# A change to a kernel

A Trainium2 kernel in raw Bass. Each change is traced through the code before it is run; then its result is given, and at the end why.

## The inputs

From the reference program:

~~~python
D_MODEL = 2048
BATCH = 1
SEQ = 128
DEPTH = 1
DEC_BATCH = 1
DEC_SEQ = 256
PAST_LEN = 128
GRID_W = 64
D_MIX = D_MODEL
D_A = D_MIX // 2
D_B = D_MIX - D_A
HEAD_A = 64
H_A = D_A // HEAD_A
CHUNK = 128
H_B = 8
HEAD_B = D_B // H_B
LORA_W = 64
LORA_A = 64
N_SHIFT = 4 * D_A + 2 * LORA_W + 2 * LORA_A
P_IN = N_SHIFT + 2 * D_B
PK_HEADS = 8
D_KEY = 256
HALF_KEY = D_KEY // 2
N_KEYS = 128
N_EXPERTS = N_KEYS * N_KEYS
TOPK = 16
TOKEN_BLOCK = 128
EPS = 1e-6
GN_EPS = 64e-5
kernel_name = "hybrid_rwkv7_chunkgmlp_peer_diffusion_step"
F32 = jnp.float32
_drawn_inputs = setup_inputs
def setup_inputs(seed: int = 0) -> dict:
    key = jax.random.key(seed)
    ks = jax.random.split(key, 40)
    nrm = lambda i, shape, s: jax.random.normal(ks[i], shape, F32) * s
    D = D_MODEL
    return {
        'x_prompt': nrm(0, (BATCH, SEQ, D), 1.0),
        'x_sample': nrm(1, (DEC_BATCH, DEC_SEQ, D), 1.0),
        'c': nrm(2, (DEC_BATCH, D), 1.0),
        'state_fwd': nrm(3, (DEC_BATCH, DEPTH, H_A, HEAD_A, HEAD_A), 0.5),
        'state_bwd': nrm(4, (DEC_BATCH, DEPTH, H_A, HEAD_A, HEAD_A), 0.5),
        'c_ctx': nrm(5, (D,), 1.0),
        'w_ada': nrm(6, (DEPTH, D, 6 * D), 0.5 * D ** -0.5),
        'b_ada': nrm(7, (DEPTH, 6 * D), 0.02),
        'g_pre1': 1.0 + nrm(8, (DEPTH, D), 0.02),
        'g_post1': 1.0 + nrm(9, (DEPTH, D), 0.02),
        'g_pre2': 1.0 + nrm(10, (DEPTH, D), 0.02),
        'g_post2': 1.0 + nrm(11, (DEPTH, D), 0.02),
        'w_in': nrm(12, (DEPTH, D, P_IN), D ** -0.5),
        'mu_shift': jax.random.uniform(ks[13], (DEPTH, N_SHIFT), F32),
        'w0': nrm(14, (DEPTH, 2, D_A), 0.5),
        'w2': nrm(15, (DEPTH, 2, LORA_W, D_A), 0.1),
        'a0': nrm(16, (DEPTH, 2, D_A), 0.3),
        'a2': nrm(17, (DEPTH, 2, LORA_A, D_A), 0.5 * LORA_A ** -0.5),
        'k_k': 0.85 + nrm(18, (DEPTH, D_A), 0.05),
        'k_a': 1.0 + nrm(19, (DEPTH, D_A), 0.05),
        'r_k': nrm(20, (DEPTH, H_A, HEAD_A), 0.1),
        'ln_x_w': 1.0 + nrm(21, (DEPTH, D_A), 0.02),
        'ln_x_b': nrm(22, (DEPTH, D_A), 0.02),
        'ln_v_w': 1.0 + nrm(23, (DEPTH, D_B), 0.02),
        'ln_v_b': nrm(24, (DEPTH, D_B), 0.02),
        'w_s': nrm(25, (DEPTH, H_B, CHUNK, CHUNK), CHUNK ** -0.5),
        'b_s': 1.0 + nrm(26, (DEPTH, H_B, CHUNK), 0.02),
        'w_out': nrm(27, (DEPTH, D_MIX, D), D_MIX ** -0.5),
        'w_query': nrm(28, (DEPTH, D, PK_HEADS * D_KEY), D ** -0.5),
        'sub_keys': nrm(29, (DEPTH, 2, PK_HEADS, N_KEYS, HALF_KEY), HALF_KEY ** -0.5),
        'expert_u': nrm(30, (DEPTH, N_EXPERTS, D), D ** -0.5),
        'expert_v': nrm(31, (DEPTH, N_EXPERTS, D), D ** -0.5),
    }
def setup_inputs(seed=0):
    import zlib
    import numpy as np
    out = dict(_drawn_inputs(seed))
    spreads = {}
    factors = {'state_fwd': 4.32,
     'state_bwd': 3.625,
     'g_post2': 8.0,
     'ln_x_w': 3.137,
     'ln_x_b': 3.403,
     'ln_v_w': 3.161,
     'ln_v_b': 3.412,
     'b_s': 3.206}
    for name, (base, spread) in spreads.items():
        noise = np.random.default_rng([zlib.crc32(name.encode()), seed]).standard_normal(out[name].shape)
        drawn = base * np.exp(spread * noise) if base else spread * noise
        out[name] = jnp.asarray(drawn.astype(out[name].dtype))
    for name, factor in factors.items():
        out[name] = (out[name] * factor).astype(out[name].dtype)
    return out
~~~

## The kernel

This version passes the check below. Parts that the changes do not touch are left out, as marked.

~~~python
from contextlib import ExitStack
import numpy as np
import concourse.bass as bass
from concourse import mybir
F32 = mybir.dt.float32
F32R = mybir.dt.float32r
U32 = mybir.dt.uint32
I32 = mybir.dt.int32
ALU = mybir.AluOpType
ACT = mybir.ActivationFunctionType
AX = mybir.AxisListType
P = 128
# ... lines 13 to 15 left out
T = CTX + LAT
TILES = T // P
# ... lines 18 to 20 left out
DB = D - DA
HEAD = 64
PAIRS = DA // P
NSHIFT = (4 * DA + 256) // P
NIN = NSHIFT + 2 * DB // P
HB = DB // P
# ... lines 27 to 29 left out
SLOTS = PKH * TOPK
EXP_HALF = float(np.exp(-0.5))
EPS = 1e-6
GN_EPS = 64e-5
RING = 2
CREDIT = 8
NEG = -3.0e38
Z_R, Z_K, Z_V, Z_G, Z_LW, Z_LA, Z_U, Z_VG = 0, 8, 16, 24, 32, 33, 34, 42
# ... lines 38 to 63 left out
COLS = {}
# ... lines 65 to 68 left out
    COLS[_name] = (_n, _w)
    _n += _w
NCOLS = _n
class Tally:
    def __init__(self, sem, start=0):
        self.sem, self.v = sem, start
class Chain:
    def __init__(self, eng, tally, it=None, per=0):
        self.eng, self.t, self.it, self.per, self.n = eng, tally, it, per, 0
    def at(self, n):
        v = self.t.v + n
        return v if self.it is None else self.it * self.per + v
    def done(self, ins):
        ins.then_inc(self.t.sem, 1)
        self.n += 1
        return self.n
    def wait(self, n=None):
        self.eng.wait_ge(self.t.sem, self.at(self.n if n is None else n))
    def link(self, ins):
        self.done(ins)
        self.wait()
    def close(self, passes=1):
        assert self.it is None or self.n == self.per, (self.n, self.per)
        self.t.v += self.n * passes
        self.n = 0
class Signal:
    def __init__(self, tally, per):
        self.t, self.per, self.n = tally, per, 0
    def inc(self, ins):
        ins.then_inc(self.t.sem, 1)
        self.n += 1
        return self.n
    def wait(self, eng, it, n):
        assert 1 <= n <= self.per, (n, self.per)
        eng.wait_ge(self.t.sem, it * self.per + self.t.v + n)
    def close(self, passes):
        assert self.n % self.per == 0, (self.n, self.per)
        self.t.v += self.per * passes
        self.n = 0
def build_program(nc, x_t, c_t, cols_in, tables_in, spread_in, w_ada, w_in, w2a2, w_s, b_s, state_t, w_out, w_query,
                  keys_t, expert_u, expert_v, u_rows, y_out, state_out):
    ctx = ExitStack()
    def sem(name, start=0):
        return Tally(ctx.enter_context(nc.semaphore(name)), start)
    def sb(stack, name, shape, dt=F32):
        return stack.enter_context(nc.sbuf_tensor(name, shape, dt))
    with ctx:
        ps = ctx.enter_context(nc.psum_tensor("ps", [P, 8, 512], F32))
        x = sb(ctx, "x", [P, KD, T])
        cols = sb(ctx, "cols", [P, NCOLS])
# ... lines 119 to 123 left out
        def table(name):
            n = TABLE_NAMES.index(name)
            return tab[:, n, :] if n < NTAB else scan_tab[:, n - NTAB, :]
# ... lines 127 to 132 left out
        loads = sem("loads")
# ... lines 134 to 146 left out
        act_to_dve = sem("act_to_dve")
# ... lines 148 to 151 left out
        class Stream:
# ... lines 153 to 156 left out
            def split(self, it, n, before=0):
                m = len(self.lows)
                t = self.lows[n % m]
                return t.sem, it * (self.per // m) + (t.v + n // m + 1 - before // m)
            def first(self, sp, weights):
# ... lines 162 to 177 left out
            def low(self, eng, it, n, ops=nc.vector):
                hi, lo = self.parts[n % len(self.parts)]
                eng.wait_ge(hi_ready.sem, it * self.per + hi_ready.v + n + 1)
                ops.tensor_tensor(lo, self.raw[n % len(self.raw)], hi.bitcast(F32), ALU.subtract
                                  ).then_inc(self.lows[n % len(self.lows)].sem, 1)
            def product(self, pe, it, n, bank, input_block=None):
                hi, lo = self.parts[n % len(self.parts)]
                pe.wait_ge(*self.split(it, n))
                pe.wait_ge(bank_free.sem, it * self.per + bank_free.v + n + 1 - RING)
# ... lines 187 to 203 left out
            def two_drains(self, eng, parts, split, drains):
                first, both = parts[0] // RING, (parts[0] + parts[1]) // RING
                for start, end, drain in ((0, first, drains[0]), (first, both - 1, drains[1])):
# ... lines 207 to 250 left out
        class Modulate:
# ... lines 252 to 255 left out
            def vector(self, dve, split, scaled=False):
                dst = self.dst
                def low(k):
                    dve.wait_ge(act_to_dve.sem, act_to_dve.v + k + 1)
                    nc.vector.tensor_tensor(hlo[:, k, :], dst[:, k, :], hhi[:, k, :].bitcast(F32),
                                            ALU.subtract).then_inc(dve_to_pe.sem, 1)
                def context(k):
                    dve.wait_ge(dve_to_act.sem, dve_to_act.v + k + 1)
                    nc.vector.tensor_scalar(dst[:, k, 0:CTX], dst[:, k, 0:CTX], mod[:, self.scale_at + k, 0:1],
                                            mod[:, self.shift_at + k, 0:1], ALU.mult, ALU.add).then_inc(ctx_modulated.sem, 1)
# ... lines 266 to 277 left out
            def scalar(self, act, split, scaled=False):
                dst = self.dst
                ch = Chain(act, act_chain)
                for k in range(KD):
                    act.wait_ge(dve_to_act.sem, dve_to_act.v + k + 1)
                    ch.done(nc.scalar.activation(dst[:, k, CTX:T], dst[:, k, CTX:T], ACT.Identity,
                                                 bias=mod[:, self.shift_at + k, 1:2], scale=mod[:, self.scale_at + k, 1:2]))
                    ch.wait()
                    act.wait_ge(ctx_modulated.sem, ctx_modulated.v + k + 1)
                    nc.scalar.activation(hhi[:, k, :], dst[:, k, :], ACT.Copy).then_inc(act_to_dve.sem, 1)
# ... lines 288 to 294 left out
        with ExitStack() as s_scope, nc.Block() as block:
# ... lines 296 to 318 left out
            def _(sp):
# ... lines 320 to 322 left out
                for n in range(ADA_FRONT):
                    if n == 2:
                        sp.dma_start(cols[:, :], cols_in).then_inc(cols_in_.sem, 16)
# ... lines 326 to 330 left out
                sp.dma_start(scan_tab[:, :, :], tables_in[:, NTAB:]).then_inc(loads.sem, 16)
                st.load(sp, NIN, w_in, start=1)
                sp.wait_ge(loads.sem, 16)
# ... lines 334 to 365 left out
            def _(act):
# ... lines 367 to 374 left out
                for n in range(ADA_FRONT):
# ... lines 376 to 379 left out
                    if n == 3:
                        act.wait_ge(pe_to_act.sem, 1)
                        nc.scalar.activation(rstd[:, :], ps[:, 7, 0:T], ACT.Sqrt, bias=eps[:, 0:1]).then_inc(act_to_dve.sem, 1)
# ... lines 383 to 404 left out
            def _(dve):
# ... lines 406 to 417 left out
                dve.wait_ge(act_to_dve.sem, 1)
# ... lines 419 to 429 left out
                def drain_shift(it, u):
# ... lines 431 to 446 left out
                    nc.vector.scalar_tensor_tensor(out=zl, in0=near[:, CTX:T], scalar=mu1[:, 2, bass.ds(j, 1)], in1=zl,
                                                   op0=ALU.mult, op1=ALU.add).then_inc(shifted.sem, 1)
# ... lines 449 to 461 left out
        c32_ready, ada_kept = sem("c32_ready"), sem("ada_kept")
        g_scope = ExitStack()
# ... lines 464 to 472 stand in the diff
            vt = sb(c_scope, "vt", [P, RING, T])
            norm = sb(c_scope, "norm", [P, PAIRS, T])
            squared, squares_sum, root_ready, inverse_ready = sem("squared"), sem("squares_sum"), sem("root_ready"), sem("inverse_ready")
# ... lines 476 to 487 stand in the diff
            def _(pe):
                for j in range(HB):
                    last = pe.matmul(ps[:, 0, 0:T], table("mean_db"), vz[:, j, :], start=(j == 0), stop=(j == HB - 1))
# ... lines 491 to 500 left out
                pe.wait_ge(loads.sem, loads.v + 48)
# ... lines 502 to 509 left out
                def over_heads(j):
                    if j == 0:
                        pe.wait_ge(inverse_ready.sem, 1)
                    if j >= RING:
                        pe.wait_ge(heads_scaled.sem, j - RING + 1)
                    pe.matmul(ps[:, 6 + j % RING, 0:T], spread[:, j * P:(j + 1) * P], inv[:, :], start=True, stop=True
                              ).then_inc(inverse_spread.sem, 1)
                def mix(j):
# ... lines 518 to 538 stand in the diff
                    act.wait_ge(dve_to_act.sem, dve_to_act.v + c + 1)
# ... lines 540 to 543 left out
                nc.scalar.activation(rstd[:, :], ps[:, 1, 0:T], ACT.Sqrt, bias=eps[:, 0:1]).then_inc(act_to_dve.sem, 1)
                def affine(j):
# ... lines 546 to 548 left out
                    nc.scalar.activation(vn[:, j % RING, :], vz[:, j, :], ACT.Identity, bias=col("ln_v_b", j), scale=col("ln_v_w", j)
                                         ).then_inc(vn_ready.sem, 1)
                def copy(j):
                    act.wait_ge(vn_turned.sem, j + 1)
# ... lines 553 to 563 stand in the diff
                ch.done(nc.vector.tensor_scalar(ka1[:, :], col("k_a", 0, PAIRS), -1.0, 1.0, ALU.mult, ALU.add))
                dve.wait_ge(pe_to_dve.sem, pe_to_dve.v + 1)
                for c in range(HB // 2):
                    v2 = vz[:, 2 * c:2 * c + 2, :]
                    nc.vector.tensor_tensor(v2, v2, ps[:, 0:1, 0:T].to_broadcast([P, 2, T]), ALU.subtract).then_inc(dve_to_act.sem, 1)
# ... lines 569 to 571 left out
                dve.wait_ge(act_to_dve.sem, act_to_dve.v + 1)
                ch.link(nc.vector.reciprocal(rstd[:, :], rstd[:, :]))
                ch.close()
                def scale(j):
                    nc.vector.tensor_tensor(vz[:, j, :], vz[:, j, :], rstd[:, :], ALU.mult).then_inc(v_scaled.sem, 1)
                def key(j):
# ... lines 578 to 594 stand in the diff
            root_ready.v += 1
# ... lines 596 to 602 left out
            dve_to_act.v += HB // 2
            act_to_dve.v += 1
        with ExitStack() as d_scope, nc.Block() as block:
# ... lines 606 to 629 stand in the diff
            tn = free[:, 0]
            xl = z[:, Z_VG:Z_VG + HB, :].rearrange("p b t -> p (b t)").rearrange("p (n g a t) -> p n g a t", n=2, g=GR, a=TILES)
            tt = buf("tt", [P, GR, TILES, P])
            vtok = buf("vtok", [P, T])
# ... lines 634 to 639 left out
            ada_row = buf("ada_row", [P, P])
            PER_PAIR = (3 * KD * 2 - ADA_FRONT) // PAIRS
            ADA_SLOTS = [(1, 0), (1, 2), (2, 0), (2, 2), (3, 0), (3, 2), (4, 0), (5, 0)]
            TURN = [(0, 1, 2), (0, 2, 1)]
# ... lines 644 to 656 stand in the diff
            init_ready, init_ready_dve = signal("init_ready", 2), signal("init_ready_dve", 2)
            xl_reset = sem("xl_reset")
            turned, tn_ready = signal("tn_turned", GR), signal("tn_ready", GR)
            xs_, xm = signal("x_products", NL * GR), signal("x_masked", NL * GR)
# ... lines 661 to 666 left out
            state_sum = signal("state_sum", 2)
            state_out_ready = signal("state_out_ready", 4)
            y_sum = signal("y_sum", 1)
            every = [v_copied, gates_in, gates, centred, factors, multiplied, halves, operands, bonus_in,
# ... lines 671 to 681 stand in the diff
            def early(t, g, b):
# ... lines 683 to 690 left out
            def _(sp):
                def load_lora(it):
                    sp.dma_start(lora[:, :, :], w2a2[bass.ds(it, 1)].rearrange("o p a c -> (o p) a c")
                                 ).then_inc(lora_landed.sem, 16)
# ... lines 695 to 698 left out
                def one(it, front):
                    sp.dma_start(s_in[:, :, :], state_t[bass.ds(it, 1)].rearrange("o p a c -> (o p) a c")
                                 ).then_inc(state_landed.sem, 16)
                    if front:
                        gates_in.wait(sp, it, 4)
# ... lines 704 to 707 left out
                    sp.dma_start(state_out[bass.ds(it, 1)].rearrange("o p a c -> (o p) a c"), s_new[:, :, :]
                                 ).then_inc(stores.sem, 16)
# ... lines 710 to 716 stand in the diff
            @block.gpsimd
            def _(pool):
# ... lines 719 to 724 left out
                for it in range(PAIRS):
# ... lines 726 to 734 left out
                    for lv, b in enumerate(LEVELS):
                        for g in range(GR):
                            tt_products.wait(pool, it, lv * GR + g + 1)
                            nc.gpsimd.tensor_copy(early(whole(xl[:, lv % 2], g), g, b),
                                                  early(table("ident"), g, b).to_broadcast([P, TILES, HEAD // b, b])
                                                  ).then_inc(xl_reset.sem, 1)
                    bonus_used.wait(pool, it, 1)
                    nc.gpsimd.tensor_scalar(zb(Z_K, it), zb(Z_K, it), colr("ln_x_b", it), None, ALU.add)
# ... lines 743 to 760 stand in the diff
                    nc.scalar.activation(ada_row[:, :], ps[:, 7, 0:P], ACT.Copy).then_inc(ada_out.sem, 1)
# ... lines 762 to 766 left out
                def one(it, more):
# ... lines 768 to 773 left out
                    for g in range(GR):
                        turned.wait(act, it, g + 1)
                        tn_ready.inc(nc.scalar.activation(tn[:, g], tiled(ps[:, INIT_BANK[g], 0:T]), ACT.Copy))
# ... lines 777 to 783 stand in the diff
                            ada_copy(it, ADA_SLOTS.index((n // GR, g)))
                        tt_products.wait(act, it, n + 1)
# ... lines 786 to 795 stand in the diff
                            rhs_in.wait(act, it, 2 * n + d + 1)
                            rhs_ready.inc(nc.scalar.activation(rs[d][:, 0:w], ps[:, 0 + d, 0:P * w].rearrange("p (a h v) -> p a h v", a=w, h=2), ACT.Copy))
# ... lines 798 to 803 left out
                    if not more:
                        nc.scalar.activation(zb(Z_G, it), zb(Z_G, it), ACT.Sigmoid)
# ... lines 806 to 863 stand in the diff
                    for d in range(2):
                        halves.inc(nc.vector.tensor_copy(half[d][:, :], half_next[d][:, :]))
# ... lines 866 to 886 left out
                    def state_starts():
                        dve.wait_ge(state_landed.sem, it * 16 + 16)
# ... lines 889 to 899 left out
                    for lv, b in enumerate(LEVELS):
# ... lines 901 to 909 left out
                        for g in range(GR):
# ... lines 911 to 913 left out
                            tadds.inc(nc.vector.tensor_tensor(t, dense(ps[:, 2 + g % 2, 0:TILES * HEAD], b), t, ALU.add))
# ... lines 915 to 921 stand in the diff
                    for d in range(2):
# ... lines 923 to 928 left out
                        ch.link(nc.vector.tensor_tensor(stm[d][:, :], ps[:, 6 + d, P:2 * P], s0[d][:, 0, :], ALU.add))
                        starts.inc(nc.vector.scalar_tensor_tensor(out=s0[d][:, 1, :], in0=stm[d][:, :], scalar=half2[d][:, 0:1],
# ... lines 931 to 951 stand in the diff
                        pe.wait_ge(c32_ready.sem, 2)
                        if it < PAIRS - 1:
                            gates.wait(pe, it + 1, 4)
# ... lines 955 to 962 left out
                def one(it, more):
                    for d in range(2):
                        multiplied.wait(pe, it, 2 * d + 2)
# ... lines 966 to 970 left out
                    v_copied.wait(pe, it, 1)
# ... lines 972 to 974 left out
                    gates.wait(pe, it, 4)
# ... lines 976 to 991 left out
                    def turn_first(g):
# ... lines 993 to 998 left out
                        turned.inc(last)
                    toks_ready.wait(pe, it, 3)
                    turn_first(0)
# ... lines 1002 to 1009 stand in the diff
                            for d in range(2):
# ... lines 1011 to 1021 left out
                    def x_product(lv, g):
# ... lines 1023 to 1031 left out
                        xs_.inc(last)
                    turn_first(2)
                    turn_first(3)
# ... lines 1035 to 1042 stand in the diff
                            if g == 2 and (lv, g) in ADA_SLOTS:
                                ada(it, ADA_SLOTS.index((lv, g)))
# ... lines 1045 to 1069 left out
                        if lv == 0:
                            if more:
                                gates.wait(pe, it + 1, 4)
# ... lines 1073 to 1113 left out
                    solved_ready.wait(pe, it, 4)
                    state_out_ready.wait(pe, it, 4)
# ... lines 1116 to 1123 stand in the diff
            for sg_ in every:
                sg_.close(PAIRS)
# ... lines 1126 to 1129 left out
        def add_to_residual(branch, gate_at, squares=None, out=None):
# ... lines 1131 to 1134 left out
            with nc.Block() as block:
                @block.vector
                def _(dve):
                    ch = Chain(dve, dve_chain)
                    scaled = {}
                    def scale(k):
# ... lines 1141 to 1151 left out
                    if squares is not None:
                        dve.wait_ge(act_to_dve.sem, act_to_dve.v + 1)
                        ch.done(nc.vector.reciprocal(rstd[:, :], rstd[:, :]))
                    ch.close()
                if squares is not None:
                    @block.scalar
                    def _(act):
# ... lines 1159 to 1162 left out
                        nc.scalar.activation(rstd[:, :], ps[:, 7, 0:T], ACT.Sqrt, bias=eps[:, 0:1]).then_inc(act_to_dve.sem, 1)
# ... lines 1164 to 1190 left out
        with ExitStack() as n_scope, nc.Block() as block:
# ... lines 1192 to 1200 left out
            def _(sp):
                sp.dma_start(spread[:, :], spread_in).then_inc(loads.sem, 16)
                st.first(sp, w_out)
                sp.wait_ge(loads.sem, loads.v + 16)
                sp.dma_start(x[:, :, :], x_t).then_inc(loads.sem, 16)
                st.load(sp, KD, w_out, start=1)
                sp.wait_ge(loads.sem, loads.v + 32)
            @block.tensor
            def _(pe):
                for j in range(PAIRS):
                    pe.matmul(ps[:, j, 0:T], table("head_mean"), z[:, j, :], start=True, stop=True).then_inc(gn_mean.sem, 1)
# ... lines 1212 to 1216 left out
                pe.wait_ge(loads.sem, loads.v + 16)
# ... lines 1218 to 1238 left out
                pe.matmul(ps[:, 7, 0:T], table("mean_d"), square_sum, start=True, stop=True).then_inc(pe_to_act.sem, 1)
# ... lines 1240 to 1245 left out
            def _(act):
# ... lines 1247 to 1252 left out
                nc.scalar.activation(hhi[:, PAIRS:KD, :], z[:, Z_U:Z_U + HB, :], ACT.Copy).then_inc(y_high.sem, 1)
# ... lines 1254 to 1267 left out
                nc.scalar.activation(rstd[:, :], ps[:, 7, 0:T], ACT.Sqrt, bias=eps[:, 0:1]).then_inc(act_to_dve.sem, 1)
            @block.vector
            def _(dve):
                for j in range(PAIRS):
                    dve.wait_ge(gn_mean.sem, j + 1)
                    nc.vector.tensor_tensor(z[:, j, :], z[:, j, :], ps[:, j, 0:T], ALU.subtract).then_inc(gn_dev.sem, 1)
# ... lines 1274 to 1276 left out
                nc.vector.tensor_tensor(hlo[:, PAIRS:KD, :], z[:, Z_U:Z_U + HB, :], hhi[:, PAIRS:KD, :].bitcast(F32),
                                        ALU.subtract).then_inc(y_split.sem, 1)
                def scale(j):
                    dve.wait_ge(inverse_spread.sem, inverse_spread.v + j + 1)
                    nc.vector.tensor_tensor(z[:, j, :], z[:, j, :], ps[:, 4 + j % 4, 0:T], ALU.mult).then_inc(heads_scaled.sem, 1)
                def add(j):
                    dve.wait_ge(heads_scaled.sem, heads_scaled.v + j + 1)
                    nc.vector.scalar_tensor_tensor(out=z[:, j, :], in0=z[:, j, :], scalar=col("ln_x_w", j), in1=z[:, Z_K + j, :],
                                                   op0=ALU.mult, op1=ALU.add).then_inc(y_summed.sem, 1)
                def low(j):
                    dve.wait_ge(y_high.sem, j + 2)
                    nc.vector.tensor_tensor(hlo[:, j, :], z[:, j, :], hhi[:, j, :].bitcast(F32), ALU.subtract).then_inc(y_split.sem, 1)
# ... lines 1289 to 1311 left out
                dve.wait_ge(act_to_dve.sem, act_to_dve.v + 1)
# ... lines 1313 to 1347 left out
        gates = sb(ctx, "gates", [P, TILES, SLOTS])
        halves_at = sb(ctx, "halves_at", [P, 2 * TILES * SLOTS])
        first, second = [halves_at[:, n * TILES * SLOTS:(n + 1) * TILES * SLOTS].rearrange("p (t s) -> p t s", t=TILES) for n in range(2)]
# ... lines 1351 to 1435 left out
        def low_of(eng, ops, m):
            r = m % 2
            eng.wait_ge(w_high.sem, m + 1)
            ops.tensor_tensor(wlo[:, r], u_raw[raw_at(m)], whi[:, r].bitcast(F32), ALU.subtract).then_inc(w_low[r].sem, 1)
# ... lines 1440 to 1453 left out
        with nc.Block() as block:
            @block.sync
            def _(sp):
                def load(r, src):
                    sp.dma_start(u_raw[r], src).then_inc(w_landed[r].sem, 16)
# ... lines 1459 to 1509 left out
                def groups(r, at):
                    sp.dma_start(gate_in[:, r].rearrange("p e t -> p (e t)"),
                                 gate_table[:, bass.ds(at, 2), :].rearrange("p e t -> p (e t)")).then_inc(gate_landed[r].sem, 16)
                    sp.dma_start(act_in[:, r].rearrange("p e t -> p (e t)"),
                                 act_table[:, bass.ds(at, 2), :].rearrange("p e t -> p (e t)")).then_inc(gate_landed[r].sem, 16)
# ... lines 1515 to 1534 left out
            def _(act):
# ... lines 1536 to 1569 left out
                nc.scalar.activation(gates[:, :, :], gates[:, :, :], ACT.Exp).then_inc(gates_exp.sem, 1)
                act.wait_ge(slots_turned.sem, 1)
                nc.scalar.activation(slot[:, :, :], ps[:, 4:7, 0:LAT], ACT.Copy).then_inc(slots_here.sem, 1)
                def gate_quad(q):
                    act.wait_ge(fa_mask.sem, q + 1)
                    for t in range(4):
                        f = fa[:, (4 * q) % 8 + t, :]
                        nc.scalar.activation(f, f, ACT.Copy, scale=slot[:, 0, 4 * q + t:4 * q + t + 1]).then_inc(fa_act.sem, 1)
# ... lines 1578 to 1658 left out
                nc.scalar.activation(accs[:, :], accs[:, :], ACT.Copy, scale=tok_sum[:, 0:1]).then_inc(evicted.sem, 1)
            @block.tensor
            def _(pe):
# ... lines 1662 to 1771 left out
                srcs = [lambda k: accs[:, k * P:(k + 1) * P], lambda k: done_tok[:, 0, k * P:(k + 1) * P],
# ... lines 1773 to 1810 left out
            def _(dve):
# ... lines 1812 to 1933 left out
                def rest(it, n):
# ... lines 1935 to 1937 left out
                    nc.vector.tensor_tensor(wlo[:, r], source, whi[:, r].bitcast(F32), ALU.subtract).then_inc(w_low[r].sem, 1)
# ... lines 1939 to 1960 left out
                nc.vector.tensor_tensor(dots[:, :], dots[:, :], gates[:, 0, :], ALU.mult).then_inc(weights_ready.sem, 1)
# ... lines 1962 to 2068 left out
~~~

## The check

Each version is built for the chip and then run in the instruction-level simulator with its race detector on. The run must end, and the outputs must be finite and agree with the reference within bounds. A version can fail by a data race, a semaphore race, a deadlock, NaN or inf, wrong values, a read of memory that it has not written, or a refusal by the build. The simulator fills memory that was never written with NaN and refuses most reads of bytes that still belong to an earlier tile.

## Change 1, to the kernel above

~~~diff
--- before.py
+++ after.py
@@ -464,9 +464,95 @@
         wide = sb(g_scope, "wide", [P, HB, T])
         kk = sb(g_scope, "kk", [P, PAIRS, T])
         ka1 = sb(g_scope, "ka1", [P, PAIRS])
+        lora = sb(g_scope, "lora", [P, 2, P])
+        sg = [sb(g_scope, f"sg{d}", [P, T]) for d in range(2)]
+        aa = [sb(g_scope, f"aa{d}", [P, T]) for d in range(2)]
+        cum = sb(g_scope, "cum", [P, T])
+        cen = [sb(g_scope, f"cen{d}", [P, T]) for d in range(2)]
+        cex = [sb(g_scope, f"cex{d}", [P, T]) for d in range(2)]
+        fac = [[sg[0], cex[0], sb(g_scope, "fac0", [P, T])], [sg[1], cen[1], sb(g_scope, "fac1", [P, T])]]
+        tot = [sb(g_scope, f"tot{d}", [P, TILES]) for d in range(2)]
+        half_next = [sb(g_scope, f"halfnext{d}", [P, TILES]) for d in range(2)]
+        kd = [sb(g_scope, f"kd{d}", [P, T]) for d in range(2)]
+        bq = aa
+        kq = [fac[0][2], fac[1][2]]
+        def signal(name, per):
+            return Signal(sem(name), per)
+        gates_in, gates = signal("gates_in", 4), signal("gates", 4)
+        centred, factors, multiplied = signal("centred", 2), signal("factors", 2), signal("multiplied", 4)
+        front_chain, lora_landed = sem("front_chain"), sem("lora_landed")
+        FRONT = 20
+        FRONT_IN_ROUND = ((2, 8), (3, 4, 9), (5, 10), (6, 7), (13, 14, 11), (12, 15), (16, 17), ())
+        def zb(first, it):
+            return z[:, bass.ds(it + first, 1), :].rearrange("p o t -> p (o t)")
+        def colr(name, it, more=0):
+            return cols[:, bass.ds(it + (COLS[name][0] + more), 1)]
+        def front_sums(pe, it, n, banks=(6, 7)):
+            if n == 0:
+                pe.wait_ge(lora_landed.sem, it * 16 + 16)
+            if n >= 2:
+                gates.wait(pe, it, n - 1)
+            r = slice(64 * (n // 2), 64 * (n // 2) + 64)
+            gates_in.inc(pe.matmul(ps[:, banks[n % 2], 0:T], lora[r, n % 2, :], z[r, (Z_LW, Z_LA)[n % 2], :], start=True, stop=True))
+        def front_gates(act, it, d, banks=(6, 7)):
+            gates_in.wait(act, it, 2 * d + 1)
+            gates.inc(nc.scalar.activation(sg[d][:, :], ps[:, banks[0], 0:T], ACT.Sigmoid, bias=colr("w0", it, PAIRS * d)))
+            gates_in.wait(act, it, 2 * d + 2)
+            gates.inc(nc.scalar.activation(aa[d][:, :], ps[:, banks[1], 0:T], ACT.Sigmoid, bias=colr("a0", it, PAIRS * d)))
+        def front_factors(act, it, d):
+            centred.wait(act, it, d + 1)
+            srcs = ((cen[d], -EXP_HALF), (cex[d], -EXP_HALF), (cen[d], EXP_HALF)) if d == 0 else (
+                (cex[d], EXP_HALF), (cen[d], EXP_HALF), (cex[d], -EXP_HALF))
+            for i, (src, sc) in enumerate(srcs):
+                nc.scalar.activation(fac[d][i][:, :], src[:, :], ACT.Exp, scale=sc)
+            factors.inc(nc.scalar.activation(half_next[d][:, :], tot[d][:, :], ACT.Exp, scale=-EXP_HALF))
+        def front_step(dve, it, n):
+            d = n // 4 if n < 8 else (n - 8) // 5
+            fc = Chain(dve, front_chain, it, FRONT)
+            if n < 8:
+                k = n % 4
+                fc.n = 7 * d + (0, 3, 4, 7)[k]
+                if k == 0:
+                    gates.wait(dve, it, 2 * d + 1)
+                    if d:
+                        fc.wait(7)
+                    for i in range(TILES):
+                        c = slice(i * P, (i + 1) * P)
+                        fc.done(nc.vector.tensor_tensor_scan(cum[:, c], table("ones"), sg[d][:, c], 0.0, ALU.mult, ALU.add))
+                elif k == 1:
+                    fc.wait()
+                    fc.done(nc.vector.tensor_scalar(tot[d][:, :], cum[:, P - 1:T:P], 0.5, None, ALU.mult))
+                elif k == 2:
+                    fc.wait()
+                    for i in range(TILES):
+                        c = slice(i * P, (i + 1) * P)
+                        fc.done(nc.vector.tensor_scalar(cen[d][:, c], cum[:, c], tot[d][:, i:i + 1], None, ALU.subtract))
+                else:
+                    fc.wait()
+                    centred.inc(nc.vector.tensor_tensor(cex[d][:, :], cen[d][:, :], sg[d][:, :], ALU.subtract))
+            else:
+                k = (n - 8) % 5
+                fc.n = 14 + 3 * d + k
+                if k == 0:
+                    gates.wait(dve, it, 2 * d + 2)
+                    fc.done(nc.vector.tensor_scalar(kd[d][:, :], aa[d][:, :], colr("k_a", it), ka1[:, bass.ds(it, 1)], ALU.mult, ALU.add))
+                elif k == 1:
+                    fc.wait()
+                    fc.done(nc.vector.tensor_tensor(kd[d][:, :], kd[d][:, :], zb(Z_K, it), ALU.mult))
+                elif k == 2:
+                    fc.done(nc.vector.tensor_tensor(aa[d][:, :], kk[:, bass.ds(it, 1), :].rearrange("p o t -> p (o t)"),
+                                                    aa[d][:, :], ALU.mult))
+                elif k == 3:
+                    factors.wait(dve, it, d + 1)
+                    fc.wait()
+                    multiplied.inc(nc.vector.tensor_tensor(bq[d][:, :], aa[d][:, :], fac[d][2][:, :], ALU.mult))
+                else:
+                    multiplied.wait(dve, it, 2 * d + 1)
+                    multiplied.inc(nc.vector.tensor_tensor(kq[d][:, :], kd[d][:, :], fac[d][2][:, :], ALU.mult))
         with ExitStack() as c_scope, nc.Block() as block:
             wsp = sb(c_scope, "wsp", [P, HB, P])
-            bsp = sb(c_scope, "bsp", [1, HB, P])
+            bsp = sb(c_scope, "bsp", [P, HB, P])
+            biased = sb(c_scope, "biased", [P, RING, T])
             spread = sb(c_scope, "spread", [16, PAIRS * P])
             inv = sb(c_scope, "inv", [16, T])
             vn = sb(c_scope, "vn", [P, RING, T])
@@ -476,12 +562,14 @@
             inverse_spread, heads_scaled = sem("inverse_spread"), sem("heads_scaled")
             vz = z[:, Z_VG:Z_VG + HB, :]
             v_scaled, vn_ready, vn_turned, vt_ready = sem("v_scaled"), sem("vn_ready"), sem("vn_turned"), sem("vt_ready")
-            mixed, gated = sem("mixed"), sem("gated")
+            tanh_done = sem("tanh_done")
+            mixed, bias_added = sem("mixed"), sem("bias_added")
             @block.sync
             def _(sp):
                 sp.dma_start(wsp[:, :, :], w_s).then_inc(loads.sem, 16)
-                sp.dma_start(bsp[:, :, :], b_s).then_inc(loads.sem, 16)
+                sp.dma_start(bsp[:, :, :], b_s.to_broadcast([P, HB, P])).then_inc(loads.sem, 16)
                 sp.dma_start(spread[:, :], spread_in).then_inc(loads.sem, 16)
+                sp.dma_start(lora[:, :, :], w2a2[0]).then_inc(lora_landed.sem, 16)
                 for r in range(3):
                     sp.dma_start(ada_buf[r], w_ada[ADA_FRONT + r]).then_inc(mod_landed[r].sem, 16)
             @block.tensor
@@ -518,21 +606,28 @@
                     u = j % RING
                     pe.wait_ge(vt_ready.sem, j + 1)
                     if j >= RING:
-                        pe.wait_ge(gated.sem, j - RING + 1)
+                        pe.wait_ge(bias_added.sem, j - RING + 1)
                     for c in range(TILES):
-                        out = ps[:, 4 + u, c * P:(c + 1) * P]
-                        pe.matmul(out, table("ones")[0:1, :], bsp[:, j, :], start=True, stop=False)
-                        last = pe.matmul(out, vt[:, u, c * P:(c + 1) * P], wsp[:, j, :], start=False, stop=True)
+                        last = pe.matmul(ps[:, 4 + u, c * P:(c + 1) * P], vt[:, u, c * P:(c + 1) * P], wsp[:, j, :],
+                                         start=True, stop=True)
                     last.then_inc(mixed.sem, 1)
+                pe.wait_ge(tanh_done.sem, 1)
+                front_sums(pe, 0, 0, (0, 1))
+                over_heads(0)
+                pe.wait_ge(act_to_dve.sem, act_to_dve.v + 1)
+                front_sums(pe, 0, 1, (0, 1))
                 for j in range(HB):
-                    over_heads(j)
+                    if j:
+                        over_heads(j)
                     turn(j)
+                    if j in (1, 2):
+                        front_sums(pe, 0, j + 1, (0, 1))
                     if j:
                         mix(j - 1)
                 mix(HB - 1)
             @block.scalar
             def _(act):
-                nc.scalar.activation(z[:, Z_LW, :], z[:, Z_LW, :], ACT.Tanh)
+                nc.scalar.activation(z[:, Z_LW, :], z[:, Z_LW, :], ACT.Tanh).then_inc(tanh_done.sem, 1)
                 for j in range(PAIRS):
                     nc.scalar.activation(norm[:, j, :], z[:, Z_K + j, :], ACT.Square, scale=col("k_k", j)).then_inc(squared.sem, 1)
                 for c in range(HB // 2):
@@ -553,11 +648,16 @@
                     if j >= RING:
                         act.wait_ge(mixed.sem, j - RING + 1)
                     nc.scalar.activation(vt[:, j % RING, :], ps[:, 2 + j % RING, 0:T], ACT.Copy).then_inc(vt_ready.sem, 1)
+                front_gates(act, 0, 0, (0, 1))
                 affine(0)
                 for j in range(HB):
                     if j + 1 < HB:
                         affine(j + 1)
                     copy(j)
+                    if j == 2:
+                        front_gates(act, 0, 1, (0, 1))
+                    if j in (3, 4):
+                        front_factors(act, 0, j - 3)
             @block.vector
             def _(dve):
                 ch = Chain(dve, dve_chain)
@@ -578,17 +678,28 @@
                     dve.wait_ge(inverse_spread.sem, j + 1)
                     nc.vector.scalar_tensor_tensor(out=kk[:, j, :], in0=z[:, Z_K + j, :], scalar=col("k_k", j), in1=ps[:, 6 + j % RING, 0:T],
                                                    op0=ALU.mult, op1=ALU.mult).then_inc(heads_scaled.sem, 1)
+                def add_bias(j):
+                    dve.wait_ge(mixed.sem, j + 1)
+                    nc.vector.tensor_tensor(biased[:, j % RING, :].rearrange("p (c t) -> p c t", c=TILES),
+                                            ps[:, 4 + j % RING, 0:T].rearrange("p (c t) -> p c t", c=TILES),
+                                            bsp[:, j:j + 1, :].to_broadcast([P, TILES, P]), ALU.add).then_inc(bias_added.sem, 1)
                 def gate(j):
-                    dve.wait_ge(mixed.sem, j + 1)
-                    nc.vector.tensor_tensor(z[:, Z_U + j, :], z[:, Z_U + j, :], ps[:, 4 + j % RING, 0:T], ALU.mult).then_inc(gated.sem, 1)
+                    dve.wait_ge(bias_added.sem, j + 1)
+                    nc.vector.tensor_tensor(z[:, Z_U + j, :], z[:, Z_U + j, :], biased[:, j % RING, :], ALU.mult)
                 scale(0)
                 scale(1)
                 key(0)
+                dve.wait_ge(loads.sem, loads.v + 48)
+                for n in range(2):
+                    front_step(dve, 0, n)
                 for j in range(HB):
                     if j + 2 < HB:
                         scale(j + 2)
                     if j + 1 < HB:
                         key(j + 1)
+                    add_bias(j)
+                    for n in FRONT_IN_ROUND[j]:
+                        front_step(dve, 0, n)
                     gate(j)
             squared.v += PAIRS
             squares_sum.v += 1
@@ -606,24 +717,12 @@
             def buf(name, shape):
                 return sb(d_scope, name, shape)
             GR = 4
-            lora = buf("lora", [P, 2, P])
             s_in = buf("s_in", [P, 2, HEAD])
             s_new = buf("s_new", [P, 2, HEAD])
             vs = buf("vs", [P, T])
-            sg = [buf(f"sg{d}", [P, T]) for d in range(2)]
-            aa = [buf(f"aa{d}", [P, T]) for d in range(2)]
-            cum = buf("cum", [P, T])
             bon = buf("bon", [P, T])
-            cen = [buf(f"cen{d}", [P, T]) for d in range(2)]
-            cex = [buf(f"cex{d}", [P, T]) for d in range(2)]
-            fac = [[sg[0], cex[0], buf("fac0", [P, T])], [sg[1], cen[1], buf("fac1", [P, T])]]
-            tot = [buf(f"tot{d}", [P, TILES]) for d in range(2)]
-            half_next = [buf(f"halfnext{d}", [P, TILES]) for d in range(2)]
             half = [buf(f"half{d}", [P, TILES]) for d in range(2)]
             half2 = [buf(f"halftwo{d}", [P, 1]) for d in range(2)]
-            kd = [buf(f"kd{d}", [P, T]) for d in range(2)]
-            bq = aa
-            kq = [fac[0][2], fac[1][2]]
             kr = [buf(f"kr{d}", [P, TILES, 2, P]) for d in range(2)]
             G = buf("G", [P, GR, TILES, 4, P])
             free = wide[:, :, :].rearrange("p b t -> p (b t)").rearrange("p (n g a t) -> p n g a t", n=2, g=GR, a=TILES)
@@ -644,13 +743,9 @@
             heads = [slice(0, HEAD), slice(HEAD, P)]
             LEVELS = (2, 4, 8, 16, 32, 64)
             NL = len(LEVELS)
-            def signal(name, per):
-                return Signal(sem(name), per)
             y_copied, state_stored = sem("y_copied"), sem("state_stored")
-            lora_landed, state_landed = sem("lora_landed"), sem("state_landed")
-            v_copied, gates_in, gates = signal("v_copied", 1), signal("gates_in", 4), signal("gates", 4)
-            centred, factors = signal("centred", 2), signal("factors", 2)
-            multiplied = signal("multiplied", 4)
+            state_landed = sem("state_landed")
+            v_copied = signal("v_copied", 1)
             halves, operands = signal("halves", 2), signal("operands", 2)
             bonus_in, bonus_sum, bonus_used = signal("bonus_in", 1), signal("bonus_sum", 1), signal("bonus_used", 1)
             scores, scores_masked = signal("scores", 12), signal("scores_masked", 12)
@@ -671,11 +766,6 @@
                      bonus_sum, bonus_used, scores, scores_masked, init_ready, init_ready_dve, turned, tn_ready, xs_, xm, tps, tadds, tt_products,
                      tt_ready, toks, toks_ready, starts, rhs_in, rhs_ready, solved, solved_ready, state_sum,
                      state_out_ready, y_sum]
-            front_chain = sem("front_chain")
-            def zb(first, it):
-                return z[:, bass.ds(it + first, 1), :].rearrange("p o t -> p (o t)")
-            def colr(name, it, more=0):
-                return cols[:, bass.ds(it + (COLS[name][0] + more), 1)]
             def tiled(t):
                 return t.rearrange("p (a t) -> p a t", a=TILES)
             INIT_BANK = (3, 0, 1, 2)
@@ -710,7 +800,6 @@
                     load_ada(PER_PAIR * it + PER_PAIR + 2)
                     sp.wait_ge(stores.sem, it * 16 + stores.v + 16)
                     sp.sem_inc(state_stored.sem, 1)
-                load_lora(0)
                 for it in range(PAIRS - 1):
                     one(it, True)
                 one(PAIRS - 1, False)
@@ -743,18 +832,6 @@
                 ch.close(PAIRS)
             @block.scalar
             def _(act):
-                K = EXP_HALF
-                def front_gates(it, d):
-                    gates_in.wait(act, it, 2 * d + 1)
-                    gates.inc(nc.scalar.activation(sg[d][:, :], ps[:, 6, 0:T], ACT.Sigmoid, bias=colr("w0", it, PAIRS * d)))
-                    gates_in.wait(act, it, 2 * d + 2)
-                    gates.inc(nc.scalar.activation(aa[d][:, :], ps[:, 7, 0:T], ACT.Sigmoid, bias=colr("a0", it, PAIRS * d)))
-                def front_factors(it, d):
-                    centred.wait(act, it, d + 1)
-                    srcs = ((cen[d], -K), (cex[d], -K), (cen[d], K)) if d == 0 else ((cex[d], K), (cen[d], K), (cex[d], -K))
-                    for i, (src, sc) in enumerate(srcs):
-                        nc.scalar.activation(fac[d][i][:, :], src[:, :], ACT.Exp, scale=sc)
-                    factors.inc(nc.scalar.activation(half_next[d][:, :], tot[d][:, :], ACT.Exp, scale=-K))
                 def ada_copy(it, slot):
                     act.wait_ge(ada_used.sem, ADA_FRONT + PER_PAIR * it + slot + 1)
                     act.wait_ge(ada_turned.sem, ADA_FRONT + PER_PAIR * it + slot)
@@ -777,7 +854,7 @@
                     if more:
                         operands.wait(act, it, 2)
                         halves.wait(act, it, 2)
-                        front_gates(it + 1, 0)
+                        front_gates(act, it + 1, 0)
                     for n in range(NL * GR):
                         g, b = n % GR, LEVELS[n // GR]
                         if (n // GR, g) in ADA_SLOTS:
@@ -786,10 +863,10 @@
                         tt_ready.inc(nc.scalar.activation(late(whole(tt, g), g, b), dense(ps[:, 4 + g % 2, 0:TILES * HEAD], b), ACT.Copy))
                         if more:
                             if n == 0:
-                                front_gates(it + 1, 1)
+                                front_gates(act, it + 1, 1)
                                 nc.scalar.activation(zb(Z_G, it), zb(Z_G, it), ACT.Sigmoid)
                             elif n in (7, 11):
-                                front_factors(it + 1, n // 4 - 1)
+                                front_factors(act, it + 1, n // 4 - 1)
                     for turn, w in ((0, 2), (2, 1)):
                         n = 0 if turn == 0 else 1
                         for d in range(2):
@@ -806,58 +883,11 @@
                     y_sum.wait(act, it, 1)
                     nc.scalar.activation(zb(Z_R, it), ps[:, 5, 0:T], ACT.Copy).then_inc(y_copied.sem, 1)
                 act.sem_inc(y_copied.sem, 1)
-                for step in (front_gates, front_factors):
-                    for d in range(2):
-                        step(0, d)
                 for it in range(PAIRS - 1):
                     one(it, True)
                 one(PAIRS - 1, False)
             @block.vector
             def _(dve):
-                FRONT = 20
-                def front_step(it, n):
-                    d = n // 4 if n < 8 else (n - 8) // 5
-                    fc = Chain(dve, front_chain, it, FRONT)
-                    if n < 8:
-                        k = n % 4
-                        fc.n = 7 * d + (0, 3, 4, 7)[k]
-                        if k == 0:
-                            gates.wait(dve, it, 2 * d + 1)
-                            if d:
-                                fc.wait(7)
-                            for i in range(TILES):
-                                c = slice(i * P, (i + 1) * P)
-                                fc.done(nc.vector.tensor_tensor_scan(cum[:, c], table("ones"), sg[d][:, c], 0.0, ALU.mult, ALU.add))
-                        elif k == 1:
-                            fc.wait()
-                            fc.done(nc.vector.tensor_scalar(tot[d][:, :], cum[:, P - 1:T:P], 0.5, None, ALU.mult))
-                        elif k == 2:
-                            fc.wait()
-                            for i in range(TILES):
-                                c = slice(i * P, (i + 1) * P)
-                                fc.done(nc.vector.tensor_scalar(cen[d][:, c], cum[:, c], tot[d][:, i:i + 1], None, ALU.subtract))
-                        else:
-                            fc.wait()
-                            centred.inc(nc.vector.tensor_tensor(cex[d][:, :], cen[d][:, :], sg[d][:, :], ALU.subtract))
-                    else:
-                        k = (n - 8) % 5
-                        fc.n = 14 + 3 * d + k
-                        if k == 0:
-                            gates.wait(dve, it, 2 * d + 2)
-                            fc.done(nc.vector.tensor_scalar(kd[d][:, :], aa[d][:, :], colr("k_a", it), ka1[:, bass.ds(it, 1)], ALU.mult, ALU.add))
-                        elif k == 1:
-                            fc.wait()
-                            fc.done(nc.vector.tensor_tensor(kd[d][:, :], kd[d][:, :], zb(Z_K, it), ALU.mult))
-                        elif k == 2:
-                            fc.done(nc.vector.tensor_tensor(aa[d][:, :], kk[:, bass.ds(it, 1), :].rearrange("p o t -> p (o t)"),
-                                                            aa[d][:, :], ALU.mult))
-                        elif k == 3:
-                            factors.wait(dve, it, d + 1)
-                            fc.wait()
-                            multiplied.inc(nc.vector.tensor_tensor(bq[d][:, :], aa[d][:, :], fac[d][2][:, :], ALU.mult))
-                        else:
-                            multiplied.wait(dve, it, 2 * d + 1)
-                            multiplied.inc(nc.vector.tensor_tensor(kq[d][:, :], kd[d][:, :], fac[d][2][:, :], ALU.mult))
                 def one(it, more):
                     ch = Chain(dve, dve_chain, it, 9)
                     factors.wait(dve, it, 2)
@@ -915,7 +945,7 @@
                             if n == 0:
                                 state_starts()
                             elif more and n >= 2:
-                                front_step(it + 1, n - 2)
+                                front_step(dve, it + 1, n - 2)
                     bonus_sum.wait(dve, it, 1)
                     v_copied.wait(dve, it, 1)
                     bonus_used.inc(nc.vector.tensor_tensor(zb(Z_K, it), ps[:, 6, 0:T], vs[:, :], ALU.mult))
@@ -931,21 +961,12 @@
                                                                   in1=table("head_sum"), op0=ALU.mult, op1=ALU.mult))
                     dve.wait_ge(state_stored.sem, it + 1)
                     y_sum.wait(dve, it, 1)
-                for n in range(18):
-                    front_step(0, n)
                 for it in range(PAIRS - 1):
                     one(it, True)
                 one(PAIRS - 1, False)
                 dve_chain.v += 9 * PAIRS
             @block.tensor
             def _(pe):
-                def front(it, n):
-                    if n == 0:
-                        pe.wait_ge(lora_landed.sem, it * 16 + 16)
-                    if n >= 2:
-                        gates.wait(pe, it, n - 1)
-                    r = slice(64 * (n // 2), 64 * (n // 2) + 64)
-                    gates_in.inc(pe.matmul(ps[:, 6 + n % 2, 0:T], lora[r, n % 2, :], z[r, (Z_LW, Z_LA)[n % 2], :], start=True, stop=True))
                 def ada(it, slot):
                     j = PER_PAIR * it + slot
                     if slot == 0:
@@ -1002,8 +1023,8 @@
                     turn_first(1)
                     scores_masked.wait(pe, it, 12)
                     if more:
-                        front(it + 1, 0)
-                        front(it + 1, 1)
+                        front_sums(pe, it + 1, 0)
+                        front_sums(pe, it + 1, 1)
                     last_y = [None]
                     def y_of(tile):
                         if tile:
@@ -1035,8 +1056,8 @@
                     for g in range(GR):
                         x_product(0, g)
                     if more:
-                        front(it + 1, 2)
-                        front(it + 1, 3)
+                        front_sums(pe, it + 1, 2)
+                        front_sums(pe, it + 1, 3)
                     for lv, b in enumerate(LEVELS):
                         for g in range(GR):
                             m = lv * GR + g
@@ -1116,8 +1137,6 @@
                     for tile in range(1, TILES):
                         y_of(tile)
                     y_sum.inc(last_y[0])
-                for n in range(4):
-                    front(0, n)
                 for it in range(PAIRS - 1):
                     one(it, True)
                 one(PAIRS - 1, False)
~~~

### Trace

**Step 1. The hunks in order.**
- g_scope gains `lora`, `sg`, `aa`, `cum`, `cen`, `cex`, `fac`, `tot`, `half_next`, `kd`; it also gains the signals `gates_in`, `gates`, `centred`, `factors`, `multiplied` and the semaphores `front_chain` and `lora_landed`. The helpers `front_sums`, `front_gates`, `front_factors`, `front_step` move there too, the first two with a `banks` argument, and `FRONT_IN_ROUND` is new.
- `bsp` goes from [1, HB, P] to [P, HB, P], and `biased` [P, RING, T] is new.
- `tanh_done` is new and `bias_added` replaces `gated`. The `bsp` load broadcasts and the `lora` load moves here.
- PE: the bias matmul is dropped. `front_sums(pe, 0, 0..3, (0, 1))` is spread before (0 and 1) and through (2 and 3) the turn and mix loop.
- ACT: Tanh increments, and gates and factors for pair 0 are interleaved.
- DVE: `add_bias` is split from `gate`, and `front_step` calls follow `FRONT_IN_ROUND`.
- The d block loses those allocations, `load_lora(0)`, and the pair-0 prologues of ACT, DVE and PE. Its other calls gain an engine argument.

**Step 2. Space.** T = 384, so one [P, T] fp32 buffer takes 1536 bytes. The c block gains 13 of these (19968), `lora` (1024), `biased` (3072) and a few small ones. `bsp` already reserved its 4096 bytes on every partition. In the d block the moved buffers were resident already, so its sum is unchanged, and its own `G` (24576), `kr` (6144) and `tt` (6144) with the rest exceed the c block's own buffers (about 35 KB). The c block is not the peak. Where g_scope closes is left out.

**Step 3. Bias path.** The old bias matmul put `bsp[0, j, t]` on every partition. The new load repeats the same row over P partitions with a DRAM source step of 0, and a source may repeat. `add_bias` adds `bsp[:, j:j + 1, :]` spread over TILES to bank 4 + j % 2: same shape [P, 3, 128], one PSUM input, output in SBUF. `dve.wait_ge(loads.sem, loads.v + 48)` covers all three loads in full. The remaining matmul now has `start=True`, so each chunk overwrites. PE reuses a bank after `bias_added` reaches j - 1, which is the bank's only reader. Values agree.

**Step 4. Do banks 0 and 1 collide?** Bank 0 held the mean, read by DVE in four subtracts that increment `dve_to_act`. ACT waits on these before squaring, and the variance lands in bank 1; PE's waits between are left out. Bank 1 is read by ACT's Sqrt, and PE waits `act_to_dve.v + 1` before `front_sums(0, 1)`. Sums 2 and 3 wait gates 1 and 2, the Sigmoids that read banks 0 and 1. The bank of the head square sums is in left-out lines. Nothing printed conflicts.

**Step 5. Tanh and lora.** `front_sums(0, 0)` reads `z[0:64, Z_LW]` after `tanh_done` 1 and `lora` after `lora_landed` 16. In the d block SP still waits `gates_in.wait(sp, it, 4)`; for pair 0 those four increments now come from the c block, on the same semaphore with base 0. That closes the reload.

**Step 6. Does the first DVE part get going?** Before the loop come `front_step` 0 and 1. Step 0 waits gates 1, which ACT's `front_gates(act, 0, 0)` gives after sum 0. Sum 0 waits only for tanh and lora. Three scans give `front_chain` 3. Step 1 sets fc.n = 3, waits 3, and increments to 4.

**Step 7. Round j = 0.** `add_bias(0)` waits `mixed` 1. PE reaches `mix(0)` after over_heads(1), turn(1) and sum 2, whose wait is gates 1. DVE issued key(1) already. Then n = 2: fc.n = 4, wait 4, three increments, value 7. Then n = 8: d = 0, k = 0, fc.n = 14. It waits gates 2 and makes one increment without a chain wait. The value becomes 8, while the local `fc.n` goes to 15.

**Step 8. Are the absolute counts still true out of order?** `fc.n` is a fixed position, valid when 0..17 run in sequence: 3 + 1 + 3 for each d gives 14 before n = 8. The new order is 0, 1, 2, 8, 3, 4, 9, ... Round j = 1 runs (3, 4, 9).
- `add_bias(1)` waits `mixed` 2. PE gives it after turn(2) and sum 3, which needs gates 2; both are available.
- n = 3: fc.n = 7, value 8 is enough, and DVE's seventh increment is step 2's last. `centred` gets its first increment.
- n = 4: d = 1, k = 0. It waits gates 3, from `front_gates(act, 0, 1)` after `copy(2)`. That copy needs turn(2) and `mixed` 1, both present. `fc.wait(7)` passes. Three scans bring the value to 11.
- n = 9: d = (9 - 8) // 5 = 0, k = 1, fc.n = 14 + 0 + 1 = 15. `elif k == 1: fc.wait()` becomes `wait_ge(front_chain, 0 * 20 + 0 + 15)`.

The increments issued before it are 3 + 1 + 3 + 1 + 3 = 11. The missing four, n = 5 (one) and n = 6 (three), stand in rounds 2 and 3, behind this wait on the same DVE stream.

**Step 9. Can anything else lift `front_chain` to 15?** Only `front_step` makes a `Chain` on it in the printed lines, always with `dve`. The tally starts at `sem(name, start=0)`, so its base is 0. The d block's uses come after this block, which cannot end while DVE stands. `centred.inc` of n = 3 goes to another semaphore. Nothing supplies the missing four.

**Step 10. What stops behind it.** `gate(1)`, `add_bias(2)` and everything after never issue. PE stops at `mix(3)` at the latest, as it waits `bias_added` 2, which exists, and then mix(4) needs 3, which does not. ACT's `front_factors(act, 0, 1)` needs `centred` 2, from n = 7 in round 3, and never gets it.

**Step 11. Other places.** `biased` slot 0 would be rewritten by `add_bias(2)` after `gate(0)` on the same engine; it is not reached. Steps 13 and 14 before 11 would also carry wrong positions. The d block in order 0..17 keeps its counts, as all 20 increments for pair 0 would be owed by this block.

**Step 12. Weighing.** The self-wait of DVE at 15 against 11 is certain on every schedule and comes before any doubtful access. The left-out PE lines for banks 0 and 1 could hide a conflict met earlier, but the printed waits point against it. The forecast is a hang in round 1 of the c block.

Verdict before the run: it deadlocks (chance of passing: 3 in 100).

### Result

The version deadlocked.

~~~text
DeadlockException: Deadlock detected!
simulate(): machine quiescent with 17 timeline(s) still parked — deadlock:
  core 0 I-1711: parked on SemWait { wait: SyncWait { sync_type: semaphore, id: 151, ant_name: Some("vn_ready"), wait_mode: sem_ge_imm, wait_value: Some(5), wait_reg: None }, receive_overhead_ns: 12 }
  core 0 I-1810: parked on SemWait { wait: SyncWait { sync_type: semaphore, id: 150, ant_name: Some("v_scaled"), wait_mode: sem_ge_imm, wait_value: Some(5), wait_reg: None }, receive_overhead_ns: 4 }
  core 0 I-1898: parked on SemWait { wait: SyncWait { sync_type: semaphore, id: 142, ant_name: Some("front_chain"), wait_mode: sem_ge_imm, wait_value: Some(15), wait_reg: None }, receive_overhead_ns: 7 }
[cut]
~~~

## Trying a fix

Step 8 already found this: `front_chain` 15 is the DVE wait of n = 9 against eleven increments. `vn_ready` 5 and `v_scaled` 5 are PE and ACT held because `scale(4)` lies behind it. Ascending order in `FRONT_IN_ROUND` supplies the counts, also mending 13 and 14 before 11.

~~~diff
--- before.py
+++ after.py
@@ -483,5 +483,5 @@
         front_chain, lora_landed = sem("front_chain"), sem("lora_landed")
         FRONT = 20
-        FRONT_IN_ROUND = ((2, 8), (3, 4, 9), (5, 10), (6, 7), (13, 14, 11), (12, 15), (16, 17), ())
+        FRONT_IN_ROUND = ((2, 3), (4, 5, 6), (7, 8), (9, 10), (11, 12, 13), (14, 15), (16, 17), ())
         def zb(first, it):
             return z[:, bass.ds(it + first, 1), :].rearrange("p o t -> p (o t)")
~~~

In ascending order each position in `front_step` equals the increments issued before it, as in the d block, and pair 0 still gives 20. Step 4 gets gates 3 after `copy(2)`, whose `v_scaled` 4 comes from `scale(3)`, issued earlier in round 1. Factors 1 and 2 need `scale(4)` and `scale(5)`, issued before steps 11 and 16. Space is unchanged. The remaining risk is likely a conflict over banks 0 and 1 in left-out lines. Chance of passing: 85 in 100.

The patched version passed the check.

The run confirms the cure: the self-wait is gone and banks 0 and 1 raise no conflict; nothing ran on a chip. Given up is only the mixing of later steps among earlier ones. "also mending 13 and 14 before 11" is false: in the change's order 19 increments stand before step 11, which waits for 17, and the first 17 include all those of steps 0 to 10. "each position" fails at steps 12 and 17 (18 against 17, 21 against 20), which never wait on it. The account of PE and ACT guessed at left-out waits.

## Why change 1 failed

A wait on a counter that only its own stream raises must have its target supplied ahead of it on that stream; this comes from the code and the message. Before the change, `for n in range(18)` kept the steps in the order that their positions assume. VectorE's queue is strict FIFO by the Trainium skill's page "PSUM — Partial Sum Buffer", so a chip would hang too.

The trace in hindsight. The trace's verdict was right, and step 8 decided it.

Step 10, "PE stops at `mix(3)` at the latest", holds as a bound, but the reason given does not bear it out: the `bias_added` 2 that `mix(3)` waits for exists, and `mix(4)` is never reached. PE likely parks earlier, in `turn(4)`, before `mix(3)` issues. ACT likewise likely parks in `affine(4)`, ahead of both `front_factors` calls.

Step 11, "Steps 13 and 14 before 11 would also carry wrong positions", is false: by the order of the tuple 17 increments stand before n = 13, whose position is 17; n = 14 then waits for 18, and n = 11 for 17.

A position that does go wrong was missed: were n = 9 only moved later, n = 5 would wait for 10 with 11 issued before it, so the wait could pass before the last scan of n = 4 has landed. The patched version removes that too.

Step 12, "comes before any doubtful access", is false: n = 4, ahead of n = 9, waits for gates 3, so `front_sums` and the Sigmoids have already used banks 0 and 1.

Step 4 rested partly on left-out lines. The patched version leaves banks 0 and 1 as they were and passes the check.

To carry over. When steps that wait on absolute positions of one counter, raised by that stream alone, are reordered on one engine's stream, sum the increments issued before each wait and compare with its target. A sum below the target is a self-deadlock, and one above the intended position may let the wait pass early.
